# A change to a kernel

A Trainium2 kernel in raw Bass. Each change is traced through the code before it is run; then its result is given, and at the end why.

## The inputs

From the reference program:

~~~python
D_MODEL = 1024
BATCH = 1
SEQ = 512
DEPTH = 2
CHUNK = 64
EPS = 1e-6
D_RNN = 1536
RNN_BLOCKS = 16
BLOCK_W = D_RNN // RNN_BLOCKS
CONV_WIDTH = 4
LRU_C = 8.0
HEAD_DIM = 64
N_Q_HEADS = D_MODEL // HEAD_DIM
N_KV_HEADS = 2
GROUP = N_Q_HEADS // N_KV_HEADS
WINDOW = 128
WINDOW_CHUNKS = WINDOW // CHUNK
KEYS_PER_BLOCK = WINDOW_CHUNKS * CHUNK
NEG_INF = -1e30
D_FF = ((8 * D_MODEL // 3 + 255) // 256) * 256
kernel_name = "yoco_rglru_swa_sink_alibi_sandwich"
_drawn_inputs = setup_inputs
def setup_inputs(seed: int = 0) -> dict:
    key = jax.random.key(seed)
    ks = jax.random.split(key, 24)
    n_a = DEPTH // 2
    n_b = DEPTH - n_a
    f32 = jnp.float32
    nrm = lambda k, shape, fan: jax.random.normal(k, shape, f32) * fan ** -0.5
    gain = lambda k, shape: 1.0 + 0.05 * jax.random.normal(k, shape, f32)
    a0 = jax.random.uniform(ks[9], (n_a, D_RNN), f32, 0.9, 0.999)
    sig = a0 ** (1.0 / LRU_C)
    return {
        "x": jax.random.normal(ks[0], (BATCH, SEQ, D_MODEL), f32),
        "a_w_in": nrm(ks[1], (n_a, D_MODEL, 2 * D_RNN), D_MODEL),
        "a_conv_w": nrm(ks[2], (n_a, CONV_WIDTH, D_RNN), CONV_WIDTH),
        "a_conv_b": 0.01 * jax.random.normal(ks[3], (n_a, D_RNN), f32),
        "a_w_rg": nrm(ks[4], (n_a, RNN_BLOCKS, BLOCK_W, BLOCK_W), BLOCK_W),
        "a_b_rg": 0.01 * jax.random.normal(ks[5], (n_a, RNN_BLOCKS, BLOCK_W), f32),
        "a_w_ig": nrm(ks[6], (n_a, RNN_BLOCKS, BLOCK_W, BLOCK_W), BLOCK_W),
        "a_b_ig": 0.01 * jax.random.normal(ks[7], (n_a, RNN_BLOCKS, BLOCK_W), f32),
        "a_lam": jnp.log(sig / (1.0 - sig)),
        "a_w_out": nrm(ks[8], (n_a, D_RNN, D_MODEL), D_RNN),
        "kv_norm": gain(ks[10], (D_MODEL,)),
        "w_kv": nrm(ks[11], (D_MODEL, 2 * N_KV_HEADS * HEAD_DIM), D_MODEL),
        "b_w_q": nrm(ks[12], (n_b, D_MODEL, N_Q_HEADS * HEAD_DIM), D_MODEL),
        "b_sinks": jax.random.normal(ks[13], (n_b, N_Q_HEADS), f32),
        "b_w_o": nrm(ks[14], (n_b, N_Q_HEADS * HEAD_DIM, D_MODEL), N_Q_HEADS * HEAD_DIM),
        "ffn_w_gu": nrm(ks[15], (DEPTH, D_MODEL, 2 * D_FF), D_MODEL),
        "ffn_w_down": nrm(ks[16], (DEPTH, D_FF, D_MODEL), D_FF),
        "mix_pre": gain(ks[17], (DEPTH, D_MODEL)),
        "mix_post": gain(ks[18], (DEPTH, D_MODEL)),
        "ffn_pre": gain(ks[19], (DEPTH, D_MODEL)),
        "ffn_post": gain(ks[20], (DEPTH, D_MODEL)),
    }
def setup_inputs(seed=0):
    import zlib
    import numpy as np
    out = dict(_drawn_inputs(seed))
    spreads = {}
    factors = {'a_b_rg': 23.658, 'a_b_ig': 8.0}
    for name, (base, spread) in spreads.items():
        noise = np.random.default_rng([zlib.crc32(name.encode()), seed]).standard_normal(out[name].shape)
        drawn = base * np.exp(spread * noise) if base else spread * noise
        out[name] = __import__('jax').numpy.asarray(drawn.astype(out[name].dtype))
    for name, factor in factors.items():
        out[name] = (out[name] * factor).astype(out[name].dtype)
    return out
~~~

## The kernel

This version passes the check below. Parts that the changes do not touch are left out, as marked.

~~~python
import concourse.bass as bass
from concourse import mybir
from contextlib import ExitStack
F32 = mybir.dt.float32
F32R = mybir.dt.float32r
I32 = mybir.dt.int32
ALU = mybir.AluOpType
ACT = mybir.ActivationFunctionType
AX = mybir.AxisListType
P = 128
D, S, R, FF = 1024, 512, 1536, 2816
DC, RC, FC = D // P, R // P, FF // P
TC = S // P
BW = 96
HD, HEADS, CHUNK = 64, 16, 64
EPS = 1e-6
MASKED = 1e33
W_COLS = 1024
CREDIT = 8
T_IN = 0
T_OUT = T_IN + 32
T_GU = [T_OUT + 16, 0]
T_DN = [T_GU[0] + 44, 0]
T_KV = T_DN[0] + 32
T_Q = T_KV + 4
T_O = T_Q + 8
T_GU[1] = T_O + 8
T_DN[1] = T_GU[1] + 44
DN_K = [6, 5, 6, 5]
DN_AT = [0, 6, 11, 17]
RI_AT = [0, 256, 640 - 128]
RI_PAIRS = [[0, 1], [0, 1, 2], [1, 2]]
RI_COLS = 896
R_TILE, I_TILE = 6, 7
# ... lines 35 to 48 stand in the diff
    return (pair, half) if 0 <= pair < PAIRS_H else None
class Count:
    def __init__(self, sem):
        self.sem, self.n, self.shift = sem, 0, 0
    def inc(self, ins):
        ins.then_inc(self.sem, 1)
        self.n += 1
        return self.n + self.shift
def repeat(eng, times, count, per_turn, body):
    if times <= 0:
        return
    start = count.n
    with eng.Fori(0, times) as i:
        count.shift = i * per_turn
        body(i)
        assert count.n - start == per_turn, (count.n - start, per_turn)
    count.n, count.shift = start + times * per_turn, 0
def trunk(nc, x, a_w_in, a_conv_w, a_conv_b, a_w_rg, a_b_rg, a_w_ig, a_b_ig, a_lam, a_w_out,
# ... lines 67 to 79 left out
    x_hi = sb("x_hi", [P, DC, S], F32R)
    x_lo = sb("x_lo", [P, DC, S], F32R)
    mix = sb("mix", [P, DC, S], F32, at["x_hi"])
# ... lines 83 to 85 left out
    ident = sb("ident", [P, P])
    ones = sb("ones", [P, P])
# ... lines 88 to 98 left out
    rstd = sb("rstd", [P, S])
    scratch = sb("scratch", [P, 4, S])
    std, sq, sq_sum = scratch[:, 0, :], scratch[:, 1:3, :], scratch[:, 3, :]
# ... lines 102 to 127 left out
    xkv_hi = sb("xkv_hi", [P, DC, S], F32R, at["o_hi"])
    xkv_lo = sb("xkv_lo", [P, DC, S], F32R, at["o_lo"])
# ... lines 130 to 132 left out
    kv = sb("kv", [P, 2, S])
# ... lines 134 to 152 left out
    o_v = b_w_o[0].rearrange("(g c d) n -> g d c n", g=2, d=HD)
    rg_v = [w[0].rearrange("(g b) c d -> c b g d", b=4) for w in (a_w_rg, a_w_ig)]
    ri_parts = [(0, 0, 96, 0, 0), (1, 0, 32, 0, 96), (1, 32, 64, 1, 0), (2, 0, 64, 1, 64), (2, 64, 32, 2, 0),
                (3, 0, 96, 2, 32)]
# ... lines 157 to 162 stand in the diff
        x_landed = [sem(f"x_landed{c}") for c in range(TC)]
        params_landed = sem("params_landed")
# ... lines 165 to 176 left out
        tiles_done = sem("tiles_done")
        xt_ready = sem("xt_ready")
# ... lines 179 to 184 stand in the diff
        h_ready = sem("h_ready")
        xhi_ready = sem("xhi_ready")
        x_ready = sem("x_ready")
# ... lines 188 to 208 left out
        dve_steps = sem("dve_steps")
        kv_read = sem("kv_read")
        khi_ready = sem("khi_ready")
        v_turned = sem("v_turned")
        vhi_ready = sem("vhi_ready")
        v_ready = sem("v_ready")
        q_read = sem("q_read")
# ... lines 216 to 234 left out
        def _(sp):
# ... lines 236 to 245 left out
            sp.dma_start(g_rows[G_KV:G_ROWS, :], kv_norm.rearrange("(c p) -> c p", p=P)).then_inc(params_landed, 16)
# ... lines 247 to 252 left out
            def group(g):
                t = T_IN + 8 * g
                lags = [4, 4, 8, 8, 4, 4]
                for p in range(6):
                    half, m = (1, 3 * g + p) if p < 3 else (0, 3 * g + p - 3)
                    src = win_v[:, :, half, bass.ds(m, 1), :].rearrange("p k o c -> p k (o c)")
                    load(t + p, p % 4, lags[p], src, W_COLS).then_inc(raw_landed[p % 4], 16)
                for which in range(2):
# ... lines 261 to 264 left out
                    for (b, r0, n, k, p0), src in zip(ri_parts, blocks):
                        lo = RI_AT[k] + BW * b
                        sp.dma_start(ri_raw[p0:p0 + n, which, lo:lo + BW], src).then_inc(ri_landed[which], 16)
# ... lines 268 to 274 left out
            def ffn(f):
                with sp.Fori(0, FC // 2) as i:
                    for s in range(4):
                        m, up = 2 * i + s // 2, s % 2
                        load(T_GU[f] + 4 * i + s, s, 4, gu_v[f][:, :, up, bass.ds(P * m, P)],
                             W_COLS).then_inc(raw_landed[s], 16)
# ... lines 281 to 287 left out
            with sp.Fori(0, 2) as i:
                for s in range(4):
# ... lines 290 to 292 left out
                    sp.wait_ge(w_lo_ready, CREDIT + T_Q + m - 4 + 1)
# ... lines 294 to 296 left out
            with sp.Fori(0, 2) as i:
                for s in range(4):
# ... lines 299 to 302 left out
                    for g in range(2):
                        sp.dma_start(raw[HD * g:HD * g + HD, s, :].rearrange("p (k n) -> p k n", n=P),
                                     halves[g]).then_inc(raw_landed[s], 16)
            ffn(1)
# ... lines 307 to 312 left out
        def _(pool):
            steps = Count(pool_steps)
            def then(ins):
                pool.wait_ge(pool_steps, steps.inc(ins))
            nc.gpsimd.memset(ri_raw[:, :, :], 0.0).then_inc(zero_ready, 1)
            then(nc.gpsimd.memset(ident[:, :], 0.0))
            then(nc.gpsimd.affine_select(out=ident[:, :], in_=ident[:, :], compare_op=ALU.not_equal, fill=1.0, base=0,
                                         pattern=[[-1, P]], channel_multiplier=1))
            nc.gpsimd.memset(ones[:, :], 1.0)
            nc.gpsimd.memset(eps[:, :], EPS)
            for n in range(HEADS):
                nc.gpsimd.memset(slopes[:, n:n + 1], -(2.0 ** (-8.0 * (n + 1) / HEADS)))
# ... lines 325 to 330 stand in the diff
                    .then_inc(xc_ready, 1)
            def y_out(g, j):
# ... lines 333 to 335 left out
                nc.gpsimd.tensor_tensor(gate[:, j, :], t_i[:, j, :], gate[:, j, :], ALU.mult).then_inc(y_ready, 1)
# ... lines 337 to 342 left out
            with pool.Fori(0, 3) as i:
# ... lines 344 to 347 left out
                xc_low(g, 2)
                y_out(g - 1, 1)
# ... lines 350 to 355 stand in the diff
            landed = [0, 0, 0, 0]
            def split_hi(t, slot, raw_slot, count, cols):
                act.wait_ge(raw_landed[raw_slot], 16 * count)
                act.wait_ge(tiles_done, CREDIT + t - 4 + 1)
                nc.scalar.copy(w_hi[:, slot, 0:cols], raw[:, raw_slot, 0:cols]).then_inc(w_hi_ready, 1)
            def split_ri(t, g, slot, which):
                act.wait_ge(ri_landed[which], 96 * (g + 1))
                act.wait_ge(tiles_done, CREDIT + t - 4 + 1)
                nc.scalar.copy(w_hi[:, slot, 0:RI_COLS], ri_raw[:, which, :]).then_inc(w_hi_ready, 1)
            def prep(k, stage, gain_col, dst_hi, squares=True):
                nc.scalar.mul(dst_hi[:, k, :], h[:, k, :], gains[:, gain_col + k:gain_col + k + 1]).then_inc(xhi_ready, 1)
                if squares:
                    n = DC * SQS[stage] + k
                    if n >= 2:
# ... lines 370 to 379 stand in the diff
            act.wait_ge(lam_abs, 1)
            nc.scalar.activation(sp_t[:, 1, :], sp_t[:, 0, :], ACT.Exp, scale=-1.0).then_inc(lam_exp, 1)
            act.wait_ge(params_ready, 1)
            for k in range(DC):
# ... lines 384 to 386 left out
                nc.scalar.mul(x_hi[:, k, :], h[:, k, :], gains[:, G_MIX_PRE + k:G_MIX_PRE + k + 1]).then_inc(xhi_ready, 1)
                if k >= 2:
                    act.wait_ge(sq_used, k - 1)
                nc.scalar.activation(sq[:, k % 2, :], h[:, k, :], ACT.Square).then_inc(sq_ready, 1)
                if k == 0:
                    for s in range(3):
                        split_hi(s, s, s, 1, W_COLS)
            root_of_mean("mix")
            def roots(g):
                act.wait_ge(ri_free, 6 + 6 * g + 3)
                for j in range(3):
                    c = 3 * g + j
# ... lines 399 to 410 left out
            def group(g, first=False):
                t = T_IN + 8 * g
                fills = [2 * g + 1, 2 * g + 1, g + 1, g + 1, 2 * g + 2, 2 * g + 2, None, None, 2 * g + 3, 2 * g + 3, g + 2]
                def ahead(p):
                    p += 3
                    if p in (R_TILE, I_TILE):
                        split_ri(t + p, g, p % 4, p - R_TILE)
                    else:
                        split_hi(t + p, p % 4, p % 4, fills[p], W_COLS)
                def xc_high(j):
                    act.wait_ge(conv_ready, 3 * g + j + 1)
                    nc.scalar.copy(xc_hi[:, j, :], xc[:, j, :]).then_inc(xchi_ready, 1)
                ahead(0)
                if not first:
                    roots(g - 1)
                ahead(1)
                xc_high(0)
                if not first:
                    y_high(g - 1, 0)
                ahead(2)
                xc_high(1)
                ahead(3)
                xc_high(2)
                if not first:
                    y_high(g - 1, 1)
                    y_high(g - 1, 2)
                for p in range(4, 7):
                    ahead(p)
# ... lines 439 to 441 left out
                act.wait_ge(tiles_done, CREDIT + t + R_TILE + 1)
# ... lines 443 to 445 left out
                ahead(7)
                act.wait_ge(tiles_done, CREDIT + t + I_TILE + 1)
# ... lines 448 to 450 left out
            group(0, first=True)
            with act.Fori(0, 3) as i:
                group(i + 1)
            def out_chunk(stage, m, bank, gain_col, t):
                n = DC * OUTS[stage] + m
                act.wait_ge(tiles_done, CREDIT + t + 1)
                nc.scalar.mul(mix[:, bass.ds(m, 1), :].rearrange("p o n -> p (o n)"), banks[bank][:, :],
                              gains[:, bass.ds(gain_col + m, 1)])
                act.wait_ge(sum_ready, n + 1)
                nc.scalar.activation(sq[:, 0, :], banks[bank][:, :], ACT.Square).then_inc(mix_free, 1)
            def w_out(i, last=False):
                for s in range(8):
                    slot = (s + 3) % 4
                    split_hi(T_OUT + 8 * i + s + 3, slot, slot, (8 if slot < 2 else 4) + 2 * i + (s + 3) // 4 + 1,
                             W_COLS if last and s >= 5 else 6 * P)
                    if not last and s == 0:
                        roots(3)
                    if not last and 1 <= s < 4:
                        y_high(3, s - 1)
                    if s >= 4:
                        out_chunk("mix0", 4 * i + s - 4, s - 4, G_MIX_POST, T_OUT + 8 * i + s)
# ... lines 472 to 491 stand in the diff
                        act.wait_ge(g_ready, n + 1)
                        nc.scalar.activation(scratch[:, a, :], scratch[:, a, :], ACT.Silu).then_inc(silu_ready, 1)
# ... lines 494 to 500 stand in the diff
                    for s in range(4):
                        slot = (s + 3) % 4
                        cols = DN_K[slot] * P
                        if last and s > 0:
                            cols = 4 * P if f == 0 else 0
                        if cols:
                            split_hi(T_DN[f] + 4 * m + s + 3, slot, slot, b2[slot] + m + (2 if s > 0 else 1), cols)
                    out_chunk(f"ffn{f}", m, 4 + par, G_FFN_POST + DC * f, T_DN[f] + 4 * m + 3)
                def two(i, last=False):
                    down(2 * i, 0)
                    down(2 * i + 1, 1, last)
                repeat(act, DC // 2 - 1, steps, 0, two)
                two(DC // 2 - 1, last=True)
# ... lines 514 to 527 stand in the diff
            nc.scalar.copy(v_hi[:, :, :], banks[3][:, :].rearrange("p (j n) -> p j n", n=P)).then_inc(vhi_ready, 1)
            nc.scalar.copy(va_hi[0:HD, 1:TC, :], banks[2][0:HD, P:S].rearrange("p (j n) -> p j n", n=P))\
                .then_inc(vhi_ready, 1)
            def q_high(m):
                act.wait_ge(q_read, m + 1)
# ... lines 533 to 544 left out
            def p_high(n):
                act.wait_ge(pt_ready, n + 1)
                if n % TC > 0:
                    nc.scalar.copy(p_hi[0:HD, n % 2, 2 * P:], banks[2 + n % 2][0:HD, 2 * P:])
# ... lines 549 to 579 left out
            base = [n + 4 for n in base]
# ... lines 581 to 591 left out
            base = [n + 4 for n in base]
            base = ffn(1, base)
# ... lines 594 to 598 left out
        def _(dve):
            v = nc.vector
            steps = Count(dve_steps)
            def then(ins):
                dve.wait_ge(dve_steps, steps.inc(ins))
            def split_lo(t, slot, raw_slot, cols):
                dve.wait_ge(w_hi_ready, t + 1)
                v.tensor_tensor(w_lo[:, slot, 0:cols], raw[:, raw_slot, 0:cols], w_hi[:, slot, 0:cols].bitcast(F32),
                                ALU.subtract).then_inc(w_lo_ready, 1)
# ... lines 608 to 611 left out
            def input_lo(k, stage, gain_col, hi, lo):
                dve.wait_ge(xhi_ready, DC * PREP[stage] + k + 1)
                v.scalar_tensor_tensor(out=lo[:, k, :], in0=h[:, k, :], scalar=gains[:, gain_col + k:gain_col + k + 1],
                                       in1=hi[:, k, :].bitcast(F32), op0=ALU.mult, op1=ALU.subtract).then_inc(x_ready, 1)
            def reciprocal_of_root(norm):
                dve.wait_ge(std_ready, NORM[norm] + 1)
                v.reciprocal(rstd[:, :], std).then_inc(rstd_ready, 1)
                dve.wait_ge(rstd_ready, NORM[norm] + 1)
            dve.sem_inc(w_lo_ready, CREDIT)
            dve.sem_inc(gu_free, 2)
            dve.sem_inc(sum_ready, 1)
# ... lines 623 to 635 left out
            then(v.tensor_scalar(sp_t[:, 0, :], sp_t[:, 2, :], 1.0 / 15, 1.0 / 13, ALU.mult, ALU.add))
            for n in (11, 9, 7, 5, 3, 1):
                then(v.tensor_tensor(sp_t[:, 0, :], sp_t[:, 0, :], sp_t[:, 2, :], ALU.mult))
                then(v.tensor_scalar(sp_t[:, 0, :], sp_t[:, 0, :], 1.0 / n, None, ALU.add))
            then(v.tensor_tensor(sp_t[:, 0, :], sp_t[:, 0, :], sp_t[:, 1, :], ALU.mult))
            then(v.tensor_scalar(sp_t[:, 0, :], sp_t[:, 0, :], 2.0, None, ALU.mult))
            then(v.tensor_tensor(sp_t[:, 0, :], sp_t[:, 0, :], sp_t[:, 3, :], ALU.add))
            v.tensor_scalar(sp2[:, :], sp_t[:, 0, :], 2.0, None, ALU.mult)
            v.tensor_scalar(sp4[:, :], sp_t[:, 0, :], -4.0, None, ALU.mult)
# ... lines 645 to 648 left out
            then(v.tensor_copy(dist[:, :], dist_i[:, :]))
            then(v.tensor_scalar(rstd[:, 0:3 * CHUNK], dist[:, :], -1.0, None, ALU.mult))
            then(v.tensor_tensor(dist[:, :], dist[:, :], rstd[:, 0:3 * CHUNK], ALU.max))
# ... lines 652 to 654 left out
            for k in range(DC):
                input_lo(k, "mix", G_MIX_PRE, x_hi, x_lo)
                if k == 0:
                    for s in range(3):
                        split_lo(s, s, s, W_COLS)
            reciprocal_of_root("mix")
            def with_gate(g):
                for j in range(3):
                    dve.wait_ge(ri_free, 6 + 6 * g + 3 + j + 1)
                    v.scalar_tensor_tensor(out=t_i[:, j, :], in0=t_i[:, j, :], scalar=1.0, in1=xc[:, j, :],
                                           op0=ALU.add, op1=ALU.mult)
            def recurrence(g, j):
                c = 3 * g + j
                dve.wait_ge(roots_ready, c + 1)
                v.scalar_tensor_tensor(out=t_u[:, j, :], in0=e_u[j], scalar=1.0, in1=t_u[:, j, :],
                                       op0=ALU.add, op1=ALU.mult)
                then(v.scalar_tensor_tensor(out=root[:, j, :], in0=e_u[j], scalar=1.0, in1=root[:, j, :],
                                            op0=ALU.add, op1=ALU.mult))
                v.tensor_scalar(t_u[:, j, :], t_u[:, j, :], -1.0, 1.0, ALU.mult, ALU.add)
                then(v.tensor_tensor(root[:, j, :], root[:, j, :], t_i[:, j, :], ALU.mult))
                v.tensor_tensor_scan(t_i[:, j, :], t_u[:, j, :], root[:, j, :], 0.0, ALU.mult, ALU.add)\
                    .then_inc(state_ready, 1)
            def group(g, first=False):
                t = T_IN + 8 * g
                def ahead(p):
                    p += 3
                    if p in (R_TILE, I_TILE):
                        split_lo_ri(t + p, p % 4, p - R_TILE)
                    else:
                        split_lo(t + p, p % 4, p % 4, W_COLS)
                def conv(j):
                    c = 3 * g + j
                    dve.wait_ge(tiles_done, CREDIT + t + j + 1)
                    if j > 0:
                        dve.wait_ge(conv_ready, c)
                    then(v.tensor_tensor(xp[:, 4:S + 4], banks[j][:, :], rstd[:, :], ALU.mult))
                    then(v.tensor_scalar(xc[:, j, :], xp[:, 1:S + 1], rnn[:, bass.ds(R_CONV_W + c, 1)],
                                         rnn[:, bass.ds(R_CONV_B + c, 1)], ALU.mult, ALU.add))
                    for k in range(1, 4):
                        ins = v.scalar_tensor_tensor(out=xc[:, j, :], in0=xp[:, 1 + k:S + 1 + k],
                                                     scalar=rnn[:, bass.ds(R_CONV_W + RC * k + c, 1)], in1=xc[:, j, :],
                                                     op0=ALU.mult, op1=ALU.add)
                        if k < 3:
                            then(ins)
                        else:
                            ins.then_inc(conv_ready, 1)
                def gate_in(j):
                    dve.wait_ge(tiles_done, CREDIT + t + 3 + j + 1)
                    v.tensor_tensor(gate[:, j, :], banks[3 + j][:, :], rstd[:, :], ALU.mult).then_inc(gate_ready, 1)
                if not first:
                    with_gate(g - 1)
                ahead(0)
                for j in range(3):
                    conv(j)
                    if j == 0 and not first:
                        recurrence(g - 1, 0)
                    ahead(j + 1)
                if not first:
                    recurrence(g - 1, 1)
                    recurrence(g - 1, 2)
                for j in range(3):
                    ahead(4 + j)
                    if j == 0 and not first:
                        dve.wait_ge(ylo_ready, 3 * g)
                    gate_in(j)
                ahead(7)
            group(0, first=True)
            repeat(dve, 3, steps, 3 * 4 + 3 * 2, lambda i: group(i + 1))
            with_gate(3)
            def sum_squares(stage, m):
                n = DC * OUTS[stage] + m
                dve.wait_ge(mix_free, 2 + n + 1)
                v.tensor_tensor(sq_sum, sq_sum, sq[:, 0, :], ALU.add).then_inc(sum_ready, 1)
            def clear_sum():
                then(v.memset(sq_sum, 0.0))
            def w_out(i, last=False):
                for s in range(8):
                    slot = (s + 3) % 4
                    split_lo(T_OUT + 8 * i + s + 3, slot, slot, W_COLS if last and s >= 5 else 6 * P)
                    if not last and s < 3:
                        recurrence(3, s)
                    if not last and s == 3:
                        clear_sum()
                    if s >= 4:
# ... lines 739 to 760 stand in the diff
                        v.tensor_tensor(scratch[:, a, :], banks[2 * a][:, :], rstd[:, :], ALU.mult).then_inc(g_ready, 1)
                        v.tensor_tensor(scratch[:, 2 + a, :], banks[2 * a + 1][:, :], rstd[:, :], ALU.mult)\
                            .then_inc(gu_free, 1)
                        dve.wait_ge(gu_free, 2 + n + 1)
                        dve.wait_ge(silu_ready, n + 1)
                        v.tensor_tensor(scratch[:, 2 + a, :], scratch[:, a, :], scratch[:, 2 + a, :], ALU.mult)\
                            .then_inc(hid_ready, 1)
                        dve.wait_ge(hidhi_ready, n + 1)
                        at_m = bass.ds(2 * i + a, 1)
# ... lines 770 to 776 stand in the diff
                def down(m, last=False):
                    for s in range(4):
                        slot = (s + 3) % 4
                        cols = DN_K[slot] * P
                        if last and s > 0:
                            cols = 4 * P if f == 0 else 0
                        if cols:
                            split_lo(T_DN[f] + 4 * m + s + 3, slot, slot, cols)
                    sum_squares(f"ffn{f}", m)
                repeat(dve, DC - 1, steps, 0, down)
# ... lines 787 to 798 stand in the diff
            dve.wait_ge(khi_ready, 1)
            v.tensor_tensor(k_lo[:, :], kv[:, 0, :], k_hi[:, :].bitcast(F32), ALU.subtract)
# ... lines 801 to 803 left out
            v.tensor_tensor(va_lo[0:HD, 1:TC, :], banks[2][0:HD, P:S].rearrange("p (j n) -> p j n", n=P),
                            va_hi[0:HD, 1:TC, :].bitcast(F32), ALU.subtract).then_inc(v_ready, 1)
            for b in range(2):
# ... lines 807 to 813 stand in the diff
                v.tensor_tensor(q_lo[:, m % 2, :], q[:, m % 2, :], q_hi[:, m % 2, :].bitcast(F32), ALU.subtract)\
                    .then_inc(qlo_ready, 1)
            def biased(m, j):
                dve.wait_ge(s_ready, TC * m + j + 1)
                c0 = CHUNK if j == 0 else 0
                for g in range(2):
                    head = m + PAIRS_H * g
                    ins = v.scalar_tensor_tensor(out=s_sb[:, m % 2, j, g, c0:], in0=dist[:, c0:],
                                                 scalar=slopes[:, head:head + 1], in1=banks[g][:, c0:3 * CHUNK],
                                                 op0=ALU.mult, op1=ALU.add)
                ins.then_inc(s_read, 1)
            def row_max(m):
                b = m % 2
                dve.wait_ge(s_read, TC * (m + 1))
                then(v.tensor_reduce(sm[:, b, 0, :], s_sb[:, b, :, :, :].rearrange("p j g w -> p (j g) w"), AX.X, ALU.max))
                sink = sinks[:, m, :, :].rearrange("p j g -> p (j g)")
                then(v.tensor_tensor(sm[:, b, 0, :], sm[:, b, 0, :], sink, ALU.max))
                v.tensor_scalar(sm[:, b, 1, :], sm[:, b, 0, :], -1.0, None, ALU.mult)
# ... lines 832 to 851 left out
            def o_low(m, half):
                dve.wait_ge(ohi_ready, 2 * m + half + 1)
                js = slice(2 * half, 2 * half + 2)
                for g in range(2):
                    rows = slice(HD * g, HD * g + HD)
                    lo = o_lo[rows, m, :].rearrange("p (j n) -> p j n", n=P)[:, js, :]
                    hi = o_hi[rows, m, :].rearrange("p (j n) -> p j n", n=P)[:, js, :]
                    ins = v.tensor_tensor(lo, o_ps[rows, js, g, :], hi.bitcast(F32), ALU.subtract)
# ... lines 860 to 883 left out
            def w_o(i, last=False):
                for s in range(4):
                    slot = (s + 3) % 4
                    split_lo(T_O + 4 * i + s + 3, slot, slot, W_COLS)
                    sum_squares("mix1", 4 * i + s)
            repeat(dve, 1, steps, 0, w_o)
            w_o(1, last=True)
            ffn(1)
            residual("out", "post_ffn1")
        @block.tensor
        def _(pe):
            def products(ps, hi_w, lo_w, hi_x, lo_x, first, final):
                nc.tensor.matmul(ps, hi_w, hi_x, start=first, stop=False)
                nc.tensor.matmul(ps, hi_w, lo_x, start=False, stop=False)
                return nc.tensor.matmul(ps, lo_w, hi_x, start=False, stop=final)
            def tile(ps, slot, at, k, first, final, hi=x_hi, lo=x_lo):
                cols = slice(at * P, at * P + P)
# ... lines 901 to 910 stand in the diff
            nc.tensor.transpose(banks[0][:, 0:G_ROWS], g_rows[0:G_ROWS, :], ident[0:G_ROWS, 0:G_ROWS]).then_inc(rows_ready, 1)
            nc.tensor.transpose(banks[1][:, 0:R_ROWS], r_rows[0:R_ROWS, :], ident[0:R_ROWS, 0:R_ROWS]).then_inc(rows_ready, 1)
            for c in range(TC):
                pe.wait_ge(x_landed[c], 16)
            def turn_x(k):
                if k >= 2:
                    pe.wait_ge(h_copied, k - 1)
                for c in range(TC):
                    ins = nc.tensor.transpose(banks[4 + k % 2][:, c * P:(c + 1) * P], x_tok[:, c, k * P:(k + 1) * P],
                                              ident[:, :])
                ins.then_inc(xt_ready, 1)
            def block_gates(g):
                for which in range(2):
                    p = R_TILE + which
                    tile_ready(T_IN + 8 * g + p)
                    if which == 0:
                        pe.wait_ge(xc_ready, 3 * g + 3)
                    for m in range(3):
# ... lines 929 to 931 left out
                        for k in ks:
                            cols = slice(RI_AT[k] + P * m, RI_AT[k] + P * m + P)
# ... lines 934 to 944 stand in the diff
            for k in range(DC):
                if k + 2 < DC:
                    turn_x(k + 2)
                pe.wait_ge(x_ready, k + 1)
                for p in range(3):
                    if k == 0:
                        tile_ready(p)
# ... lines 952 to 960 stand in the diff
                for p in range(6):
                    xg_tile(g, p)
                block_gates(g)
            def out_part(s, ks, i, first=False):
                for k in ks:
                    if first:
                        pe.wait_ge(ylo_ready, k + 1)
                    ins = tile(banks[s % 4][:, :], s % 4, k % 6, k, k == 0, k == RC - 1, y_hi, y_lo)
                if ks[-1] % 6 == 5:
                    ins.then_inc(tiles_done, 1)
            def w_out(i, first=False):
                for s in range(4):
                    m = 4 * i + s
                    tile_ready(T_OUT + 8 * i + s)
                    if first:
# ... lines 976 to 978 left out
                    out_part(s, range(6), i, first and s == 0)
                if first:
                    tile_ready(T_OUT + 4)
                    out_part(4, range(6, 9), i, True)
                    tile_ready(T_OUT + 5)
# ... lines 984 to 986 left out
                for s in range(6 if first else 4, 8):
                    tile_ready(T_OUT + 8 * i + s)
                    out_part(s, range(6, 12), i)
            w_out(0, first=True)
            w_out(1)
            def sum_block(norm, stage):
                pe.wait_ge(sum_ready, 1 + DC * (OUTS[stage] + 1))
# ... lines 994 to 1014 stand in the diff
                def down(m, par, first=False):
                    pe.wait_ge(mix_free, DC * OUTS[f"ffn{f}"] + m + 1)
                    for s in range(4):
                        tile_ready(T_DN[f] + 4 * m + s)
                        for n in range(DN_K[s]):
                            k = DN_AT[s] + n
                            if first:
                                pe.wait_ge(hidlo_ready, FC * f + k + 1)
                            ins = tile(banks[4 + par][:, :], s, n, k, k == 0, k == FC - 1, hid_hi, hid_lo)
                        ins.then_inc(tiles_done, 1)
                down(0, 0, first=True)
                down(1, 1)
                with pe.Fori(0, DC // 2 - 1) as i:
                    for a in range(2):
                        down(2 * i + 2 + a, a)
            ffn(0)
            sum_block("post_ffn0", "ffn0")
            for k in range(DC):
                pe.wait_ge(x_ready, DC * PREP["kv"] + k + 1)
                for u in range(2):
                    s = 2 * (k // 4) + u
                    if k % 4 == 0:
                        tile_ready(T_KV + s)
# ... lines 1038 to 1050 stand in the diff
                    if m >= 3:
                        pe.wait_ge(q_read, m)
# ... lines 1053 to 1059 stand in the diff
                if j == 0:
# ... lines 1061 to 1068 stand in the diff
                    rows = slice(HD * g, HD * g + HD)
                    qs = slice(j * P, (j + 1) * P)
# ... lines 1071 to 1073 left out
            def turn(n):
# ... lines 1075 to 1081 left out
                for g in range(2):
                    ins = nc.tensor.transpose(bank[:, g * P:(g + 1) * P], s_sb[:, b, j, g, CHUNK:3 * CHUNK], ident[:, :])
                if j > 0:
                    for g in range(2):
                        ins = nc.tensor.transpose(bank[0:HD, (2 + g) * P:(3 + g) * P], s_sb[:, b, j, g, 0:CHUNK],
                                                  ident[:, :])
                ins.then_inc(pt_ready, 1)
            def values(n):
# ... lines 1090 to 1093 left out
                o = o_ps[:, j, :, :].rearrange("p g n -> p (g n)")
                both, before = slice(0, 2 * P), slice(2 * P, 4 * P)
                ins = products(o, v_hi[:, j, :], v_lo[:, j, :], p_hi[:, n % 2, both], p_lo[:, n % 2, both], True, j == 0)
                if j > 0:
                    ins = products(o, va_hi[0:HD, j, :], va_lo[0:HD, j, :], p_hi[0:HD, n % 2, before],
# ... lines 1099 to 1107 stand in the diff
                for j in range(TC):
                    if 0 <= TC * m + j - 4 < TC * PAIRS_H:
# ... lines 1110 to 1112 left out
                    if 3 <= m + 3 < PAIRS_H:
                        q_chunk(m + 3, Q_PARTS[j])
# ... lines 1115 to 1117 left out
            def w_o(m, s):
                tile_ready(T_O + m)
# ... lines 1120 to 1122 left out
                ins.then_inc(tiles_done, 1)
            with pe.Fori(0, 2) as i:
                for s in range(4):
                    w_o(4 * i + s, s)
            ffn(1)
# ... lines 1128 to 1152 left out
~~~

## The check

Each version is built for the chip and then run in the instruction-level simulator with its race detector on. The run must end, and the outputs must be finite and agree with the reference within bounds. A version can fail by a data race, a semaphore race, a deadlock, NaN or inf, wrong values, a read of memory that it has not written, or a refusal by the build. The simulator fills memory that was never written with NaN and refuses most reads of bytes that still belong to an earlier tile.

## Change 1, to the kernel above

~~~diff
--- before.py
+++ after.py
@@ -35,14 +35,14 @@
 PREP = {"mix": 0, "ffn0": 1, "kv": 2, "q": 3, "ffn1": 4}
 SQS = {"mix": 0, "ffn0": 1, "kv": 2, "ffn1": 3}
 RES = {"ffn0": 0, "kv": 1, "ffn1": 2, "out": 3}
-BLOCK_NORM = {"post_mix0": 0, "post_ffn0": 1, "post_mix1": 2, "post_ffn1": 3}
+NORM = {"post_mix0": 0, "post_ffn0": 1, "post_mix1": 2, "post_ffn1": 3}
 NORM = {"mix": 0, "post_mix0": 1, "ffn0": 2, "post_ffn0": 3, "kv": 4, "post_mix1": 5, "ffn1": 6, "post_ffn1": 7}
 OUTS = {"mix0": 0, "ffn0": 1, "mix1": 2, "ffn1": 3}
 G_MIX_PRE, G_MIX_POST, G_FFN_PRE, G_FFN_POST, G_KV, G_ROWS = 0, 16, 32, 48, 64, 72
 R_CONV_W, R_CONV_B, R_BRG, R_BIG, R_LAM, R_ROWS = 0, 48, 60, 72, 84, 96
 PAIRS_H = HEADS // 2
 STEPS = range(-1, PAIRS_H + 2)
-Q_BANK = [4, 1] + [5] * 6
+Q_BANK = [4, 5, 6] + [5] * 5
 Q_PARTS = [range(0, 2), range(2, 4), range(4, 6), range(6, 8)]
 def o_half(m, j):
     pair, half = (m - 2, 1) if j == 1 else (m - 1, 0) if j == 3 else (-1, 0)
@@ -157,6 +157,7 @@
     with ExitStack() as ctx:
         banks = [ctx.enter_context(nc.psum_tensor(f"bank{b}", [P, S], F32)) for b in range(6)]
         o_ps = ctx.enter_context(nc.psum_tensor("o_ps", [P, TC, 2, P], F32))
+        q_ps = {4: banks[4][:, :], 5: banks[5][:, :], 6: o_ps[:, 0:2, :, :].rearrange("p j g n -> p (j g n)")}
         stat = o_ps[:, 2:4, :, :].rearrange("p j g n -> p (j g n)")
         def sem(name):
             return ctx.enter_context(nc.semaphore(name))
@@ -179,6 +180,7 @@
         h_copied = sem("h_copied")
         sq_ready = sem("sq_ready")
         sq_used = sem("sq_used")
+        total_ready = sem("total_ready")
         stat_ready = sem("stat_ready")
         std_ready = sem("std_ready")
         rstd_ready = sem("rstd_ready")
@@ -325,6 +327,19 @@
             nc.gpsimd.memset(xp[:, 0:4], 0.0)
             nc.gpsimd.iota(dist_i[:, :], pattern=[[-1, 3 * CHUNK]], base=CHUNK, channel_multiplier=1)\
                 .then_inc(consts_ready, 1)
+            def add_squares(stage):
+                for k in range(1, DC):
+                    n = DC * SQS[stage] + k
+                    pool.wait_ge(sq_ready, n + 1)
+                    if k == 1:
+                        ins = nc.gpsimd.tensor_tensor(sq_sum, sq[:, 0, :], sq[:, 1, :], ALU.add)
+                    else:
+                        pool.wait_ge(sq_used, n)
+                        ins = nc.gpsimd.tensor_tensor(sq_sum, sq_sum, sq[:, k % 2, :], ALU.add)
+                    ins.then_inc(sq_used, 2 if k == 1 else 1)
+                pool.wait_ge(sq_used, DC * (SQS[stage] + 1))
+                pool.sem_inc(total_ready, 1)
+            add_squares("mix")
             def xc_low(g, j):
                 pool.wait_ge(xchi_ready, 3 * g + j + 1)
                 nc.gpsimd.tensor_tensor(xc_lo[:, j, :], xc[:, j, :], xc_hi[:, j, :].bitcast(F32), ALU.subtract)\
@@ -350,6 +365,9 @@
                 y_out(g - 1, 2)
             for j in range(3):
                 y_out(3, j)
+            add_squares("ffn0")
+            add_squares("kv")
+            add_squares("ffn1")
         @block.scalar
         def _(act):
             steps = Count(act_steps)
@@ -370,10 +388,7 @@
                         act.wait_ge(sq_used, n - 1)
                     nc.scalar.activation(sq[:, k % 2, :], h[:, k, :], ACT.Square).then_inc(sq_ready, 1)
             def root_of_mean(norm):
-                if norm in SQS:
-                    act.wait_ge(sq_used, DC * (SQS[norm] + 1))
-                else:
-                    act.wait_ge(stat_ready, BLOCK_NORM[norm] + 1)
+                act.wait_ge(stat_ready, NORM[norm] + 1)
                 nc.scalar.activation(std, stat, ACT.Sqrt, bias=eps[:, 0:1], scale=1.0 / D).then_inc(std_ready, 1)
             act.sem_inc(ri_free, 6)
             act.sem_inc(mix_free, 2)
@@ -472,20 +487,26 @@
             w_out(0)
             w_out(1, last=True)
             base = [8 + 4, 8 + 4, 4 + 4, 4 + 4]
-            def residual(stage, norm, gain_col, dst_hi=None):
+            def residual(stage, norm, gain_col, dst_hi=None, after=lambda k: None):
                 root_of_mean(norm)
                 for k in range(DC):
                     if stage == "out":
                         continue
                     act.wait_ge(h_ready, DC * RES[stage] + k + 1)
                     prep(k, stage, gain_col, dst_hi)
+                    after(k)
             def ffn(f, base):
-                residual(f"ffn{f}", f"post_mix{f}", G_FFN_PRE + DC * f, x_hi)
+                def fourth(k):
+                    if k == 3:
+                        split_hi(T_GU[f] + 3, 3, 3, base[3] + 1, W_COLS)
+                residual(f"ffn{f}", f"post_mix{f}", G_FFN_PRE + DC * f, x_hi, fourth)
                 root_of_mean(f"ffn{f}")
-                def pairs(i, last=False):
+                def pairs(i, first=False, last=False):
                     for a in range(2):
                         n = FC * f + 2 * i + a
                         for s in (2 * a, 2 * a + 1):
+                            if first and s == 0:
+                                continue
                             slot = (s + 3) % 4
                             cols = DN_K[slot] * P if last and s > 0 else W_COLS
                             split_hi(T_GU[f] + 4 * i + s + 3, slot, slot, base[slot] + i + (2 if s > 0 else 1), cols)
@@ -494,7 +515,9 @@
                         act.wait_ge(hid_ready, n + 1)
                         nc.scalar.copy(hid_hi[:, bass.ds(2 * i + a, 1), :].rearrange("p o n -> p (o n)"),
                                        scratch[:, 2 + a, :]).then_inc(hidhi_ready, 1)
-                repeat(act, FC // 2 - 1, steps, 0, pairs)
+                pairs(0, first=True)
+                with act.Fori(0, FC // 2 - 2) as i:
+                    pairs(i + 1)
                 pairs(FC // 2 - 1, last=True)
                 b2 = [n + FC // 2 for n in base]
                 def down(m, par, last=False):
@@ -514,14 +537,16 @@
                 return [n + DC for n in b2]
             base = ffn(0, base)
             split_hi(T_KV + 3, 3, 3, base[3] + 1, 4 * P)
-            residual("kv", "post_ffn0", G_KV, xkv_hi)
-            root_of_mean("kv")
+            def first_queries(k):
+                if k >= 6:
+                    split_hi(T_Q + k - 6, k - 6, k - 6, base[k - 6] + 3, W_COLS)
+            residual("kv", "post_ffn0", G_KV, xkv_hi, first_queries)
             base = [n + 1 for n in base]
-            for s in range(3):
-                split_hi(T_Q + s, s, s, base[s] + 2, W_COLS)
             for k in range(DC):
                 nc.scalar.mul(x_hi[:, k, :], h[:, k, :], gains[:, G_MIX_PRE + DC + k:G_MIX_PRE + DC + k + 1])\
                     .then_inc(xhi_ready, 1)
+            root_of_mean("kv")
+            split_hi(T_Q + 2, 2, 2, base[2] + 2, W_COLS)
             act.wait_ge(kv_read, 1)
             nc.scalar.copy(k_hi[:, :], kv[:, 0, :]).then_inc(khi_ready, 1)
             act.wait_ge(v_turned, 1)
@@ -739,22 +764,33 @@
                         sum_squares("mix0", 4 * i + s - 4)
             w_out(0)
             w_out(1, last=True)
-            def residual(stage, norm, gain_col=None, hi=None, lo=None):
+            def residual(stage, norm, gain_col=None, hi=None, lo=None, after=lambda k: None):
                 reciprocal_of_root(norm)
+                def scaled(k):
+                    return steps.inc(v.tensor_tensor(mix[:, k, :], mix[:, k, :], rstd[:, :], ALU.mult))
+                done = scaled(0)
                 for k in range(DC):
-                    then(v.tensor_tensor(mix[:, k, :], mix[:, k, :], rstd[:, :], ALU.mult))
+                    mine, done = done, scaled(k + 1) if k + 1 < DC else 0
+                    dve.wait_ge(dve_steps, mine)
                     v.tensor_tensor(h[:, k, :], h[:, k, :], mix[:, k, :], ALU.add).then_inc(h_ready, 1)
                     if hi is not None and k > 0:
                         input_lo(k - 1, stage, gain_col, hi, lo)
+                        after(k - 1)
                 if hi is not None:
                     input_lo(DC - 1, stage, gain_col, hi, lo)
+                    after(DC - 1)
             def ffn(f):
-                residual(f"ffn{f}", f"post_mix{f}", G_FFN_PRE + DC * f, x_hi, x_lo)
+                def fourth(k):
+                    if k == 3:
+                        split_lo(T_GU[f] + 3, 3, 3, W_COLS)
+                residual(f"ffn{f}", f"post_mix{f}", G_FFN_PRE + DC * f, x_hi, x_lo, fourth)
                 reciprocal_of_root(f"ffn{f}")
-                def pairs(i, last=False):
+                def pairs(i, first=False, last=False):
                     for a in range(2):
                         n = FC * f + 2 * i + a
                         for s in (2 * a, 2 * a + 1):
+                            if first and s == 0:
+                                continue
                             slot = (s + 3) % 4
                             split_lo(T_GU[f] + 4 * i + s + 3, slot, slot, DN_K[slot] * P if last and s > 0 else W_COLS)
                         dve.wait_ge(tiles_done, CREDIT + T_GU[f] + 4 * i + 2 * a + 1 + 1)
@@ -770,7 +806,9 @@
                         v.tensor_tensor(hid_lo[:, at_m, :].rearrange("p o n -> p (o n)"), scratch[:, 2 + a, :],
                                         hid_hi[:, at_m, :].rearrange("p o n -> p (o n)").bitcast(F32),
                                         ALU.subtract).then_inc(hidlo_ready, 1)
-                repeat(dve, FC // 2 - 1, steps, 0, pairs)
+                pairs(0, first=True)
+                with dve.Fori(0, FC // 2 - 2) as i:
+                    pairs(i + 1)
                 pairs(FC // 2 - 1, last=True)
                 dve.wait_ge(hidlo_ready, FC * (f + 1))
                 clear_sum()
@@ -787,12 +825,14 @@
                 down(DC - 1, last=True)
             ffn(0)
             split_lo(T_KV + 3, 3, 3, 4 * P)
-            residual("kv", "post_ffn0", G_KV, xkv_hi, xkv_lo)
-            reciprocal_of_root("kv")
-            for s in range(3):
-                split_lo(T_Q + s, s, s, W_COLS)
+            def first_queries(k):
+                if k >= 6:
+                    split_lo(T_Q + k - 6, k - 6, k - 6, W_COLS)
+            residual("kv", "post_ffn0", G_KV, xkv_hi, xkv_lo, first_queries)
             for k in range(DC):
                 input_lo(k, "q", G_MIX_PRE + DC, x_hi, x_lo)
+            reciprocal_of_root("kv")
+            split_lo(T_Q + 2, 2, 2, W_COLS)
             dve.wait_ge(tiles_done, CREDIT + T_KV + 3 + 1)
             v.tensor_tensor(kv[:, 1, :], banks[1][:, :], rstd[:, :], ALU.mult)
             v.tensor_tensor(kv[:, 0, :], banks[0][:, :], rstd[:, :], ALU.mult).then_inc(kv_read, 1)
@@ -807,7 +847,7 @@
                 then(v.memset(s_sb[:, b, 0, :, 0:CHUNK], -1e30))
             def q_in(m):
                 dve.wait_ge(tiles_done, CREDIT + T_Q + m + 1)
-                v.scalar_tensor_tensor(out=q[:, m % 2, :], in0=banks[Q_BANK[m]][:, :], scalar=HD ** -0.5, in1=rstd[:, :],
+                v.scalar_tensor_tensor(out=q[:, m % 2, :], in0=q_ps[Q_BANK[m]], scalar=HD ** -0.5, in1=rstd[:, :],
                                        op0=ALU.mult, op1=ALU.mult).then_inc(q_read, 1)
             def q_low(m):
                 dve.wait_ge(qhi_ready, m + 1)
@@ -901,10 +941,9 @@
                 return products(ps, w_hi[:, slot, cols], w_lo[:, slot, cols], hi[:, k, :], lo[:, k, :], first, final)
             def tile_ready(t):
                 pe.wait_ge(w_lo_ready, CREDIT + t + 1)
-            def sum_chunk(stage, k):
-                pe.wait_ge(sq_ready, DC * SQS[stage] + k + 1)
-                ins = nc.tensor.matmul(stat, ones[:, :], sq[:, k % 2, :], start=(k == 0), stop=(k == DC - 1))
-                ins.then_inc(sq_used, 1)
+            def sum_input(norm):
+                pe.wait_ge(total_ready, SQS[norm] + 1)
+                nc.tensor.matmul(stat, ones[:, :], sq_sum, start=True, stop=True).then_inc(stat_ready, 1)
             pe.sem_inc(tiles_done, CREDIT)
             pe.wait_ge(consts_ready, 1)
             pe.wait_ge(params_landed, 16 * 11)
@@ -934,11 +973,13 @@
                             ins = products(banks[3 * which + m][:, :], w_hi[:, p % 4, cols], w_lo[:, p % 4, cols],
                                            xc_hi[:, k, :], xc_lo[:, k, :], k == ks[0], k == ks[-1])
                     ins.then_inc(tiles_done, 1)
-            def xg_tile(g, p):
+            def xg_tile(g, p, norm=None):
                 tile_ready(T_IN + 8 * g + p)
                 pe.wait_ge(ri_free, 6 * g + p + 1)
                 for k in range(DC):
                     ins = tile(banks[p][:, :], p % 4, k, k, k == 0, k == DC - 1)
+                    if norm and k == 3:
+                        sum_input(norm)
                 ins.then_inc(tiles_done, 1)
             turn_x(0)
             turn_x(1)
@@ -952,9 +993,8 @@
                     ins = tile(banks[p][:, :], p, k, k, k == 0, k == DC - 1)
                     if k == DC - 1:
                         ins.then_inc(tiles_done, 1)
-                sum_chunk("mix", k)
             for p in range(3, 6):
-                xg_tile(0, p)
+                xg_tile(0, p, "mix" if p == 3 else None)
             block_gates(0)
             with pe.Fori(0, 3) as i:
                 g = i + 1
@@ -994,21 +1034,27 @@
                 nc.tensor.matmul(stat, ones[:, :], sq_sum, start=True, stop=True).then_inc(stat_ready, 1)
             def ffn(f):
                 sum_block(f"post_mix{f}", f"mix{f}")
-                def pair(n, a, first=False):
+                for k in range(DC):
+                    pe.wait_ge(x_ready, DC * PREP[f"ffn{f}"] + k + 1)
+                    for s in range(3):
+                        if k == 0:
+                            tile_ready(T_GU[f] + s)
+                        ins = tile(banks[s][:, :], s, k, k, k == 0, k == DC - 1)
+                        if k == DC - 1:
+                            ins.then_inc(tiles_done, 1)
+                tile_ready(T_GU[f] + 3)
+                for k in range(DC):
+                    ins = tile(banks[3][:, :], 3, k, k, k == 0, k == DC - 1)
+                    if k == 3:
+                        sum_input(f"ffn{f}")
+                ins.then_inc(tiles_done, 1)
+                def pair(n, a):
                     pe.wait_ge(gu_free, FC * f + n + 1)
-                    tile_ready(T_GU[f] + 2 * n)
-                    tile_ready(T_GU[f] + 2 * n + 1)
-                    for k in range(DC):
-                        if first:
-                            pe.wait_ge(x_ready, DC * PREP[f"ffn{f}"] + k + 1)
-                        for u in range(2):
+                    for u in range(2):
+                        tile_ready(T_GU[f] + 2 * n + u)
+                        for k in range(DC):
                             ins = tile(banks[2 * a + u][:, :], 2 * a + u, k, k, k == 0, k == DC - 1)
-                            if k == DC - 1:
-                                ins.then_inc(tiles_done, 1)
-                        if first:
-                            sum_chunk(f"ffn{f}", k)
-                pair(0, 0, first=True)
-                pair(1, 1)
+                        ins.then_inc(tiles_done, 1)
                 with pe.Fori(0, FC // 2 - 1) as i:
                     for a in range(2):
                         pair(2 * i + 2 + a, a)
@@ -1038,13 +1084,14 @@
                     ins = tile(banks[u][:, :], s, k % 4, k, k == 0, k == DC - 1, xkv_hi, xkv_lo)
                     if k % 4 == 3:
                         ins.then_inc(tiles_done, 1)
-                sum_chunk("kv", k)
-            pe.wait_ge(kv_read, 1)
-            for j in range(TC):
-                ins = nc.tensor.transpose(banks[3][:, j * P:(j + 1) * P], kv[:, 1, j * P:(j + 1) * P], ident[:, :])
-            for j in range(1, TC):
-                ins = nc.tensor.transpose(banks[2][0:HD, j * P:(j + 1) * P], kv[:, 1, j * P - HD:j * P], ident[:, :])
-            ins.then_inc(v_turned, 1)
+            def turn_v():
+                pe.wait_ge(kv_read, 1)
+                for j in range(TC):
+                    ins = nc.tensor.transpose(banks[3][:, j * P:(j + 1) * P], kv[:, 1, j * P:(j + 1) * P], ident[:, :])
+                for j in range(1, TC):
+                    ins = nc.tensor.transpose(banks[2][0:HD, j * P:(j + 1) * P], kv[:, 1, j * P - HD:j * P],
+                                              ident[:, :])
+                ins.then_inc(v_turned, 1)
             def q_chunk(m, ks):
                 if ks[0] == 0:
                     tile_ready(T_Q + m)
@@ -1053,7 +1100,7 @@
                 for k in ks:
                     if m == 0:
                         pe.wait_ge(x_ready, DC * PREP["q"] + k + 1)
-                    ins = tile(banks[Q_BANK[m]][:, :], m % 4, k, k, k == 0, k == DC - 1)
+                    ins = tile(q_ps[Q_BANK[m]], m % 4, k, k, k == 0, k == DC - 1)
                 if ks[-1] == DC - 1:
                     ins.then_inc(tiles_done, 1)
             def scores(m, j):
@@ -1061,8 +1108,6 @@
                     pe.wait_ge(qlo_ready, m + 1)
                 if m > 0 or j > 0:
                     pe.wait_ge(s_read, TC * m + j)
-                else:
-                    pe.wait_ge(q_read, 2)
                 c0 = CHUNK if j == 0 else 0
                 keys = slice(j * P - CHUNK + c0, j * P + P)
                 for g in range(2):
@@ -1099,9 +1144,11 @@
                                    p_lo[0:HD, n % 2, before], False, True)
                 if j % 2:
                     ins.then_inc(o_ready, 1)
-            pe.wait_ge(kv_read, 1)
-            q_chunk(0, range(DC))
+            q_chunk(0, range(0, 5))
+            sum_input("kv")
+            q_chunk(0, range(5, 8))
             q_chunk(1, range(DC))
+            turn_v()
             q_chunk(2, range(DC))
             pe.wait_ge(v_ready, 1)
             for m in STEPS:
~~~

### Trace

1. The diff in order.
 - Constants: `BLOCK_NORM` is renamed to a second `NORM`, replaced by the full `NORM` on the next line. `Q_BANK` becomes `[4, 5, 6] + [5] * 5`.
 - Views: `q_ps` maps key 6 to `o_ps[:, 0:2]`. `stat` stays on `o_ps[:, 2:4]`.
 - Semaphore `total_ready` is new.
 - Pool gains `add_squares`, run for mix before the recurrence work and for ffn0, kv, ffn1 after it. It touches `sq`, `sq_sum`, `sq_ready`, `sq_used`, `total_ready`.
 - ACT: `root_of_mean` always waits `stat_ready >= NORM[norm] + 1`. `residual` gets `after`; ffn splits tile 3 early; the first `pairs` is peeled; two q tiles split early; `root_of_mean("kv")` moves after the q inputs.
 - DVE: the same reordering, with a pipelined `scaled`; `q_in` reads `q_ps`.
 - PE: `sum_chunk` goes, `sum_input` comes. It sits inside `xg_tile(0, 3, "mix")`, inside the fourth ffn tile and between two parts of `q_chunk(0, ...)`. The ffn start is rewritten, `turn_v` moves, and the `q_read >= 2` wait in `scores` is removed.

2. Names. After both assignments `NORM` is the full table with mix 0, post_mix0 1, ffn0 2, post_ffn0 3, kv 4, post_mix1 5, ffn1 6, post_ffn1 7. `stat_ready` gets one increment per `sum_input` or `sum_block`, and PE issues them in that order, so mix waits 1, post_mix0 waits 2, ffn0 waits 3. The duplicated line is dead.

3. `sq_used` by hand for mix. Pool k=1 waits `sq_ready >= 2`, adds the two squares and raises `sq_used` by 2. At k=2 it waits `sq_ready >= 3` and `sq_used >= 2`, then makes 3; at k=7 it waits 7 and makes 8. ACT at k=2 waits `sq_used >= 1`, satisfied by the 2; at k=7 it waits 6. For ffn0, k=0 has n=8 and waits 7, which is the add of k=6 that read `sq[:, 0]`. The counts close. Pool operands are SBUF only, so the rule that GpSimd cannot reach PSUM is kept.
 The increment of 2 on an engine instruction: the Trainium skill lists compute semaphores as incremented by 1, without saying whether the builder refuses 2. This remains a small doubt.

4. Question: can mix's `sum_input` on PE be reached? After the k loop PE runs `xg_tile(0, p, "mix" if p == 3 else None)`. Its first line is `tile_ready(T_IN + 8 * g + p)`, that is `pe.wait_ge(w_lo_ready, CREDIT + t + 1)` with t = 3, so `w_lo_ready >= 12`. Only then come k=0 to 3 and `sum_input(norm)`, which raises `stat_ready` to 1.

5. Who raises `w_lo_ready` to 12? DVE begins with `dve.sem_inc(w_lo_ready, CREDIT)`, giving 8. In its mix loop, at k=0, `for s in range(3): split_lo(s, s, s, W_COLS)` makes 9, 10, 11. Next comes `reciprocal_of_root("mix")`. Tile 3 is split in `group(0, first=True)` through `ahead(0)`, where p becomes 3; that call stands after `reciprocal_of_root("mix")` in DVE's program.

6. `reciprocal_of_root("mix")` does `dve.wait_ge(std_ready, NORM[norm] + 1)`, so `std_ready >= 1`. That increment belongs to ACT's Sqrt in `root_of_mean("mix")`, which now first does `act.wait_ge(stat_ready, NORM[norm] + 1)`, so `stat_ready >= 1`.

7. Does ACT split tile 3 before that wait? Its mix loop has `for s in range(3): split_hi(s, s, s, 1, W_COLS)` at k=0, then `root_of_mean("mix")`, then `group(0, first=True)`, whose `ahead(0)` does `split_hi(t + 3, 3, 3, ...)`. So `w_hi` slot 3 is also filled only after the wait.

8. Could another `stat_ready` increment rescue it? The printed places are `sum_block` and `sum_input`. The first `sum_block` follows `w_out`, far later on PE. Some lines before DVE's loop and in ACT's loop are left out, but an early tile 3 there would duplicate the printed `ahead(0)` and shift every later `w_lo_ready` count by one, since `tile_ready` counts one increment per tile.

9. The cycle: PE holds at `w_lo_ready >= 12` with value 11; DVE holds at `std_ready >= 1`; ACT holds at `stat_ready >= 1`, owed by PE behind its wait. Pool completes the mix total, sets `total_ready` to 1 and cannot help. In the old code mix's sum ran as `sum_chunk("mix", k)` inside the loop over tiles 0 to 2, ahead of tile 3, so ACT was released by `sq_used` reaching 8.

10. Does ffn share it? There `fourth(k)` at k=3 splits tile `T_GU[f] + 3` on both ACT and DVE inside `residual`, before the root. `pairs(0, first=True)` skips s=0, so no double split. PE's wait for that tile is met. The mix stage got no counterpart.

11. kv: `first_queries` splits q tiles 0 and 1 at k=6 and 7. Their ACT waits need KV tiles 0 and 1, finished after PE's k=3, and `base[k - 6] + 3` before the increment equals the old `base[s] + 2` after it. The x inputs for q are issued before `root_of_mean("kv")` on ACT and before `reciprocal_of_root("kv")` on DVE, so `q_chunk(0, range(0, 5))` can proceed to `sum_input("kv")`.

12. Memory, briefly. `sq_sum` for ffn0 is rewritten by Pool after `sq_ready >= 10`; ACT raises that after `stat_ready` for post_mix0, so PE has read the old sum. q chunk 2 in bank 6 and `stat` in bank 7 are disjoint. Removing `q_read >= 2` leaves banks 0 and 1 covered by `kv_read` in `turn_v`, as chunk 1 moved to bank 5. For f=1, the dropped `gu_free` waits of 23 and 24 are already met by 2 + 22.

13. Weighing: the increment of 2 is only a doubt about the builder. The three-engine cycle is certain on every schedule and is met near the start, before any output. The forecast is that the version hangs, with PE waiting for tile 3 while ACT and DVE wait for the mix statistic.

Verdict before the run: it deadlocks (chance of passing: 3 in 100).

### Result

The version deadlocked.

~~~text
DeadlockException: Deadlock detected!
simulate(): machine quiescent with 10 timeline(s) still parked — deadlock:
  Core 0: DVE waits for ACT, ACT waits for PE, PE waits for DVE.
  The program has branches, so an instruction said to be still to come may never run.
  Core 0: DVE is stuck at I-2364 (Reciprocal, kernel.py:643): std_ready (Sem128) is 0 and must be >= 1. ACT I-920 (Activation, kernel.py:392) would add 1, but ACT is stuck at it; 7 more instructions would add to it.
  Core 0: ACT is stuck at I-920 (Activation, kernel.py:392): stat_ready (Sem127) is 0 and must be >= 1. PE I-3881 (Matmult, kernel.py:946) would add 1, but comes 13 instructions after I-3867, where PE is stuck; 7 more instructions would add to it.
  Core 0: PE is stuck at I-3867 (EventSemaphore, just before kernel.py:936): w_lo_ready (Sem120) is 11 and must be >= 12. DVE I-2367 (TensorTensor, kernel.py:631) would add 1, but comes 2 instructions after I-2364, where DVE is stuck; 88 more instructions would add to it.
  Core 0: SP is stuck at I-144 (DMACopy, kernel.py:243): w_lo_ready (Sem120) is 11 and must be >= 13. DVE I-2367 (TensorTensor, kernel.py:631) would add 1, but comes 2 instructions after I
~~~

## Trying a fix

Steps 4 to 9 found this cycle: DVE at `std_ready` 0 of 1, ACT at `stat_ready` 0 of 1, PE at `w_lo_ready` 11 of 12. The repair must split tile 3 before the root on ACT and DVE, exactly once, as `fourth` does in ffn.

~~~diff
--- before.py
+++ after.py
@@ -407,4 +407,6 @@
                     for s in range(3):
                         split_hi(s, s, s, 1, W_COLS)
+                if k == 3:
+                    split_hi(3, 3, 3, 1, W_COLS)
             root_of_mean("mix")
             def roots(g):
@@ -436,6 +438,6 @@
                     act.wait_ge(conv_ready, 3 * g + j + 1)
                     nc.scalar.copy(xc_hi[:, j, :], xc[:, j, :]).then_inc(xchi_ready, 1)
-                ahead(0)
                 if not first:
+                    ahead(0)
                     roots(g - 1)
                 ahead(1)
@@ -682,5 +684,7 @@
                 if k == 0:
                     for s in range(3):
-                        split_lo(s, s, s, W_COLS)
+                            split_lo(s, s, s, W_COLS)
+                    if k == 3:
+                        split_lo(3, 3, 3, W_COLS)
             reciprocal_of_root("mix")
             def with_gate(g):
@@ -729,5 +733,5 @@
                 if not first:
                     with_gate(g - 1)
-                ahead(0)
+                    ahead(0)
                 for j in range(3):
                     conv(j)
~~~

The early split brings `w_lo_ready` to 12 without the root, so PE can reach `sum_input("mix")`. The skipped first `ahead(0)` keeps one increment per tile. Tile 3's raw wait stays at 16, since `fills[3]` is 1 in group 0. The remaining risk is a fault the hang hid, such as an unordered reuse of `sq`, `sq_sum` or bank 6, or an allocation in the left-out lines that overlaps slot 3. The printed counts close, so passing is likely. Chance of passing: 84 in 100.

The patched version deadlocked.

~~~text
DeadlockException: Deadlock detected!
simulate(): machine quiescent with 10 timeline(s) still parked — deadlock:
  Core 0: ACT waits for PE, PE waits for DVE, DVE waits for ACT.
  The program has branches, so an instruction said to be still to come may never run.
  Core 0: ACT is stuck at I-923 (Activation, kernel.py:392): stat_ready (Sem127) is 0 and must be >= 1. PE I-3879 (Matmult, kernel.py:950) would add 1, but comes 13 instructions after I-3865, where PE is stuck; 7 more instructions would add to it.
  Core 0: PE is stuck at I-3865 (EventSemaphore, just before kernel.py:940): w_lo_ready (Sem120) is 11 and must be >= 12. DVE I-2377 (TensorTensor, kernel.py:633) would add 1, but comes 7 instructions after I-2364, where DVE is stuck; 87 more instructions would add to it.
[cut]
~~~

### A second try, on top of the first

The first try's cause stands, but its patch fell short on DVE. ACT now splits tile 3 before its root, yet `w_lo_ready` is still 11 and PE still needs 12. DVE remains parked at I-2364, the number its `Reciprocal` had before, so no split was added ahead of it. The added `if k == 3:` was indented one level too deep, inside `if k == 0:`, and never runs. The first `ahead(0)` was also skipped, so tile 3 has no DVE split at all; the increment named in the message, I-2377, would belong to tile 4. PE waits for DVE, DVE for ACT's `std_ready`, ACT for PE's `stat_ready`. The repair must place the split in the loop body, right after `input_lo` at k = 3. The nested branch stays dead.

~~~diff
--- before.py
+++ after.py
@@ -682,4 +682,6 @@
             for k in range(DC):
                 input_lo(k, "mix", G_MIX_PRE, x_hi, x_lo)
+                if k == 3:
+                    split_lo(3, 3, 3, W_COLS)
                 if k == 0:
                     for s in range(3):
~~~

At k = 3 DVE waits `w_hi_ready >= 4`, which ACT reaches without any root, and raises `w_lo_ready` from 11 to 12. PE then runs tile 3 and `sum_input("mix")`, which frees ACT and DVE. The dead branch adds no second increment, so later counts keep one per tile. The risk is a race or count the hang hid in the ffn, kv or query changes; the printed waits there close, which makes a pass likely. Chance of passing: 84 in 100.

The patched version passed the check.

The run confirms that the early split on both ACT and DVE ends the hang and that the races and values pass; no chip was run. It cures the fault and keeps every part of the change. The inputs from k = 4 on now queue behind tile 3's load. The dead `if k == 3:` inside `if k == 0:` should go. Calling `sum_input("mix")` before tile 3's `tile_ready` would break the ring too (not run); PE would then wait for `total_ready` before it starts tile 3.

## Why change 1 failed

The deciding rule comes from the code: each queue passes its waits in program order, so no ring of waits may lead back to a later instruction of a queue that is already waiting. Before the change, `sum_chunk("mix", k)` ran beside tiles 0 to 2, so the statistic needed no tile 3. A chip would hang too (not run); the Trainium skill's page on debugging hangs names unsatisfiable semaphore waits as a usual cause.

The trace in hindsight. The forecast was right. Steps 4 to 7 decided it and hold, and step 9 names the ring. Recounted: `NORM` has eight entries, matching one pending increment plus 7 more; `sq_used` reaches 8; the dropped `gu_free` waits 23 and 24 are met by 2 + 22. The doubt in step 3 over `then_inc(sq_used, 2 ...)` is settled for the builder and simulator: the program was built, and the patched version keeps that line. Step 8 reasoned about left-out lines, and the first message bears it out: the next DVE increment is I-2367, behind I-2364. Step 10 shows the form of the repair in `fourth`: the test on k belongs to the loop over k, and the skipped `ahead(0)` is safe only once each engine has its early split.

To carry over. When a reduction is moved from a loop into the middle of a later tile, check that every engine filling that tile does so before any wait of its own that depends, directly or through another engine, on the reduction's result, at each stage where the move is made.
